# A change to a kernel

A Trainium2 kernel in Tile. Each change is traced through the code before it is run; then its result is given, and at the end why.

## The inputs

From the reference program:

~~~python
D_MODEL = 2048
BATCH = 1
SEQ = 512
DEPTH = 1
D_MIX = D_MODEL
NSA_HEADS = 16
NSA_KV_GROUPS = 4
NSA_REP = NSA_HEADS // NSA_KV_GROUPS
HEAD_DIM = 64
NSA_WIDTH = NSA_HEADS * HEAD_DIM
GMLP_WIDTH = D_MIX - NSA_WIDTH
GMLP_GROUPS = 8
GMLP_GROUP_DIM = GMLP_WIDTH // GMLP_GROUPS
GMLP_CHUNK = 128
CMP_BLOCK = 32
CMP_STRIDE = 16
CMP_HIDDEN = 256
SEL_BLOCK = 64
SEL_TOPK = 16
WINDOW = 512
Q_BLOCK = 128
N_BRANCH = 3
Q_COLS = NSA_WIDTH
KV_COLS = NSA_KV_GROUPS * HEAD_DIM
GATE_COLS = NSA_HEADS * N_BRANCH
IN_COLS = Q_COLS + 6 * KV_COLS + GATE_COLS + 2 * GMLP_WIDTH
D_FF = 5632
CONV_WIDTH = 3
NORM_EPS = 1e-6
LN_EPS = 1e-5
NEG_BIG = -1e30
SEL_BIG = 1e9
kernel_name = "hybrid_nsa_gmlp_convffn"
_drawn_inputs = setup_inputs
def setup_inputs(seed: int = 0) -> dict:
    key = jax.random.key(seed)
    ks = jax.random.split(key, 18)
    f32 = jnp.float32
    nrm = lambda k, shape, s: jax.random.normal(k, shape, f32) * s
    return {
        "x": nrm(ks[0], (BATCH, SEQ, D_MODEL), 1.0),
        "attn_norm_w": 1.0 + nrm(ks[1], (D_MODEL,), 0.02),
        "w_in": nrm(ks[2], (D_MODEL, IN_COLS), D_MODEL ** -0.5),
        "q_norm_w": 1.0 + nrm(ks[3], (HEAD_DIM,), 0.02),
        "k_norm_w": 1.0 + nrm(ks[4], (N_BRANCH, HEAD_DIM), 0.02),
        "cmp_pos": nrm(ks[5], (2, CMP_BLOCK, HEAD_DIM), 0.1),
        "cmp_w1": nrm(ks[6], (2, CMP_BLOCK * HEAD_DIM, CMP_HIDDEN), (CMP_BLOCK * HEAD_DIM) ** -0.5),
        "cmp_w2": nrm(ks[7], (2, CMP_HIDDEN, HEAD_DIM), CMP_HIDDEN ** -0.5),
        "gmlp_ln_w": 1.0 + nrm(ks[8], (GMLP_WIDTH,), 0.02),
        "gmlp_ln_b": nrm(ks[9], (GMLP_WIDTH,), 0.02),
        "spatial_w": nrm(ks[10], (GMLP_GROUPS, GMLP_CHUNK, GMLP_CHUNK), 0.5 * GMLP_CHUNK ** -0.5),
        "spatial_b": 1.0 + nrm(ks[11], (GMLP_GROUPS, GMLP_CHUNK), 0.1),
        "w_out": nrm(ks[12], (D_MIX, D_MODEL), D_MIX ** -0.5),
        "ffn_norm_w": 1.0 + nrm(ks[13], (D_MODEL,), 0.02),
        "w_up": nrm(ks[14], (D_MODEL, 2 * D_FF), D_MODEL ** -0.5),
        "conv_w": nrm(ks[15], (CONV_WIDTH, 2 * D_FF), CONV_WIDTH ** -0.5),
        "conv_b": nrm(ks[16], (2 * D_FF,), 0.02),
        "w_down": nrm(ks[17], (D_FF, D_MODEL), D_FF ** -0.5),
    }
def setup_inputs(seed=0):
    import zlib
    import numpy as np
    out = dict(_drawn_inputs(seed))
    spreads = {}
    factors = {'attn_norm_w': 4.316,
     'q_norm_w': 8.0,
     'k_norm_w': 8.0,
     'gmlp_ln_w': 8.0,
     'gmlp_ln_b': 8.0,
     'ffn_norm_w': 4.065,
     'conv_b': 4.262}
    for name, (base, spread) in spreads.items():
        noise = np.random.default_rng([zlib.crc32(name.encode()), seed]).standard_normal(out[name].shape)
        drawn = base * np.exp(spread * noise) if base else spread * noise
        out[name] = jnp.asarray(drawn.astype(out[name].dtype))
    for name, factor in factors.items():
        out[name] = (out[name] * factor).astype(out[name].dtype)
    return out
~~~

## The kernel

This version passes the check below.

~~~python
from contextlib import ExitStack
import numpy as np
import concourse.bass as bass
import concourse.tile as tile
from concourse import mybir
from concourse.masks import make_identity
from concourse._compat import with_exitstack
F32 = mybir.dt.float32
F32R = mybir.dt.float32r
I32 = mybir.dt.int32
AF = mybir.ActivationFunctionType
ALU = mybir.AluOpType
PSUM = bass.MemoryType.PSUM
DRAM = bass.MemoryType.DRAM
P = 128
T = 512
D = 2048
KT = D // P
NH, NG, R, DH = 16, 4, 4, 64
NCMP, CS, CB = 31, 16, 32
FF = 5632
FT = FF // P
NEG = -1e34
FLOOR = -1e31
SLOPES = np.power(2.0, -8.0 * np.arange(1, NH + 1) / NH).astype(np.float32)
S1, S2, S3 = 368, 320, 384
START = 8
LAG = 0
PARTS = {3: (0, 1, 2, 3, 3), 5: (0, 1, 3, 4, 5), 7: (0, 1, 3, 5, 7), 9: (0, 1, 4, 7, 9)}
WLO = (2, 5)
QUOTA = ((3, 3, 1, 1),) * 5
CHUNKS = (12, 12, 10, 10)
@with_exitstack
def layer(ctx: ExitStack, tc: tile.TileContext, xT, xtok, anw, fnw, w_kc, w_zv, w_zu, w_s1, w_s2, w_s3,
          w_q, cw1, cw2, cpos, qnw, knw, lnw, lnb, spw, spb, woa, wob, wu, wd, cv, dtab, ctab, out):
    nc = tc.nc
    V, A, G, TE = nc.vector, nc.scalar, nc.gpsimd, nc.tensor
    def pool(name, bufs=1, side=None, **kw):
        return tc.tile_pool(name=name, bufs=bufs, side=side, reuse_waits="tile", **kw)
    const = ctx.enter_context(pool("const"))
    ctx_b = ExitStack()
    ctx_g = ExitStack()
    acst = ctx_b.enter_context(pool("acst", side="right"))
    ident = const.tile([P, P], F32, name="ident")
    make_identity(nc, ident)
    ones = const.tile([P, 1], F32, name="ones")
    V.memset(ones, 1.0)
    anw_s = acst.tile([P, KT], F32, name="anw_s")
    G.dma_start(anw_s, anw)
    warm = const.tile([P, 1], F32, name="warm")
    A.activation(warm, ones, AF.Gelu_apprx_tanh)
    fnw_s = const.tile([P, KT], F32, name="fnw_s")
    G.dma_start(fnw_s, fnw)
    cv_s = const.tile([P, 2 * FT, 4], F32, name="cv_s")
    G.dma_start(cv_s, cv)
    qnw_s = acst.tile([P, NH, DH], F32, name="qnw_s")
    G.dma_start(qnw_s[:, 0], qnw.to_broadcast([P, DH]))
    for h in range(NH - 1, -1, -1):
        G.tensor_scalar(qnw_s[:, h], qnw_s[:, 0], float(np.float32(DH ** -0.5 / float(SLOPES[h]))), None, op0=ALU.mult)
    dist = acst.tile([P, T], F32, name="dist")
    G.dma_start(dist, dtab)
    cdist = acst.tile([P, 4, 32], F32, name="cdist")
    G.dma_start(cdist, ctab)
    knw_s = acst.tile([P, 3, DH], F32, name="knw_s")
    for i in range(3):
        G.dma_start(knw_s[:, i], knw[i:i + 1].to_broadcast([P, DH]))
    cpos_s = acst.tile([P, 2, 16], F32, name="cpos_s")
    G.dma_start(cpos_s, cpos)
    gates = acst.tile([P, 4, 48], F32, name="gates")
    rstd = const.tile([P, 4], F32, name="rstd")
    rrow = const.tile([P, T], F32, name="rrow")
    small = ctx.enter_context(pool("small", 2))
    def rsqrt(dst, x):
        n = x.free_size() if hasattr(x, "free_size") else x.shape[-1]
        t = small.tile([P, 32], F32, tag="nt", name="nt")[:, :n]
        ti = small.tile([P, 32], I32, tag="nti", name="nti")[:, :n]
        y = small.tile([P, 32], F32, tag="ny", name="ny")[:, :n]
        V.tensor_scalar(ti, x.bitcast(I32), 1, None, op0=ALU.logical_shift_right)
        V.tensor_scalar(y.bitcast(I32), ti, -1.0, float(0x5F3759DF), op0=ALU.mult, op1=ALU.add)
        for i in range(3):
            V.tensor_tensor(t, x, y, op=ALU.mult)
            V.tensor_tensor(t, t, y, op=ALU.mult)
            V.tensor_scalar(t, t, -0.5, 1.5, op0=ALU.mult, op1=ALU.add)
            V.tensor_tensor(y if i < 2 else dst, y, t, op=ALU.mult)
    def mean_rsqrt(dst, ss, n, eps):
        m = small.tile([P, 32], F32, tag="nm", name="nm")[:, :ss.shape[-1]]
        V.tensor_scalar(m, ss, 1.0 / n, eps, op0=ALU.mult, op1=ALU.add)
        rsqrt(dst, m)
    wraw = ctx.enter_context(pool("wraw", 3))
    wsp = ctx.enter_context(pool("wsp", 3))
    chunks = []
    for j in range(8):
        chunks.append((w_kc[j], 1024))
    for p, n in ((0, 6), (1, 2)):
        for j in range(n):
            chunks.append((w_zv[p, j], 1024))
        for j in range(4):
            chunks.append((cw1[p, j], 1024))
        for j in range(n, 8):
            chunks.append((w_zv[p, j], 1024))
    for p in range(2):
        for j in range(8):
            chunks.append((w_zu[p, j], 1024))
    for p in range(2):
        for j in range(8):
            chunks.append((w_q[p, j], 1024))
    for w, n in ((w_s1, S1), (w_s2, S2), (w_s3, S3)):
        for j in range(8):
            chunks.append((w[j], 2 * n))
    for f in range(16):
        chunks.append((wob[f], 1024))
    for p in range(4):
        for j in range(4):
            chunks.append((woa[p, j], 1024))
    f0 = 0
    for c in CHUNKS:
        for p in range(f0 // 2, (f0 + c) // 2):
            for j in range(8):
                chunks.append((wu[p, j], 1024))
        for p in range(4):
            for j in range(f0 // 2, (f0 + c) // 2):
                chunks.append((wd[p, j], 1024))
        f0 += c
    raws, splits = [], []
    st = {"i": 0}
    def load_next(parts=1):
        if len(raws) < len(chunks):
            ap, n = chunks[len(raws)]
            t = wraw.tile([P, 1024], F32, tag="wraw", name="wraw")[:, :n]
            for i in range(parts):
                s = slice(n * i // parts, n * (i + 1) // parts)
                nc.sync.dma_start(t[:, s], ap[:, s])
            raws.append((t, n))
    def split_part(t, n, hi, lo, j, parts, eng):
        s = slice(n * j // parts, n * (j + 1) // parts)
        A.copy(hi[:, s], t[:, s])
        eng.tensor_tensor(lo[:, s], t[:, s], hi[:, s].bitcast(F32), op=ALU.subtract)
    def split_next(parts=0):
        i = len(splits)
        if i < len(chunks):
            while len(raws) < min(i + 2, len(chunks)):
                load_next()
            t, n = raws[i]
            hi = wsp.tile([P, 1024], F32R, tag="whi", name="whi")[:, :n]
            lo = wsp.tile([P, 1024], F32R, tag="wlo", name="wlo")[:, :n]
            if not parts:
                parts = 2 if i == 0 else 1
                for j in range(parts):
                    split_part(t, n, hi, lo, j, parts, V)
            splits.append((hi, lo))
            return t, n, hi, lo
    def next_w():
        i = st["i"]
        st["i"] += 1
        while len(splits) < min(i + 2, len(chunks)):
            split_next()
        return splits[i]
    pend = []
    def later(n, fn, *a):
        pend.append([n, fn, a])
    def tick():
        for e in list(pend):
            e[0] -= 1
            if e[0] <= 0:
                pend.remove(e)
                e[1](*e[2])
    def mm3(o, ah, al, bh, bl, start, stop):
        TE.matmul(o, ah, bh, start=start, stop=False)
        TE.matmul(o, ah, bl, start=False, stop=False)
        TE.matmul(o, al, bh, start=False, stop=stop)
    def panel_fm(banks, hs, nk, hook=None):
        for j in range(nk // 2):
            hi, lo = next_w()
            for c in range(4):
                for k in range(2):
                    kt = 2 * j + k
                    w = slice(k * 512 + c * 128, k * 512 + c * 128 + 128)
                    mm3(banks[c], hi[:, w], lo[:, w], hs[kt][0], hs[kt][1], kt == 0, kt == nk - 1)
            if hook:
                hook(j)
            tick()
    def panel_tm(banks, hs, n, hook=None):
        for j in range(8):
            hi, lo = next_w()
            for t in range(4):
                s = slice(t * 128, t * 128 + 128)
                for k in range(2):
                    kt = 2 * j + k
                    w = slice(k * n, k * n + n)
                    o = banks[t][:, :n]
                    TE.matmul(o, hs[kt][0][:, s], hi[:, w], start=kt == 0, stop=False)
                    TE.matmul(o, hs[kt][0][:, s], lo[:, w], start=False, stop=False)
                    TE.matmul(o, hs[kt][1][:, s], hi[:, w], start=False, stop=kt == 15)
            if hook:
                hook(j)
            tick()
    def split(dh, dl, x, eng=None):
        A.copy(dh, x)
        (eng or V).tensor_tensor(dl, x, dh.bitcast(F32), op=ALU.subtract)
    KC = [acst.tile([P, P], F32R, name=f"kc{i}") for i in range(2)]
    VC = acst.tile([32, NG, P], F32R, name="vc")
    dram = ctx.enter_context(pool("dram", space=DRAM))
    QD = [dram.tile([P, R, T], F32R, name=f"qd{g}") for g in range(NG)]
    KD = [dram.tile([P, NG, 4, 2, P], F32R, name=f"kd{i}") for i in range(2)]
    VD = [dram.tile([P, 1024], F32R, name=f"vd{g}") for g in range(NG)]
    AD = [dram.tile([P, 4, 4, P], F32R, name=f"ad{g}") for g in range(NG)]
    with pool("h") as hp, \
            pool("pan", space=PSUM) as pan, \
            pool("mis", 4, space=PSUM) as mis:
        def newpanel():
            return [pan.tile([P, T], F32, tag=f"pb{i}", name=f"pb{i}") for i in range(4)]
        def row_bcast():
            b = pan.tile([P, T], F32, tag="pb3", name="rowb")
            for t in range(4):
                TE.transpose(b[:, t * 128:(t + 1) * 128], rstd[:, t:t + 1].to_broadcast([P, P]), ident)
            A.copy(rrow, b)
        H = []
        for k in range(KT):
            H.append((hp.tile([P, T], F32R, name=f"hh{k}"), hp.tile([P, T], F32R, name=f"hl{k}")))
        gm = ExitStack()
        gm1 = gm.enter_context(pool("gm1"))
        v_s = gm1.tile([P, 4, 1024], F32, name="v_s")
        vsum = gm1.tile([P, 2, 4], F32, name="vsum")
        with pool("cmp") as cp, pool("xin", 3) as xin:
            banks = [mis.tile([P, T], F32, tag="misc", name=f"kv{i}") for i in range(4)]
            ssq = cp.tile([P, 4, 2], F32, name="ssq")
            def load_x(j):
                x2 = xin.tile([P, 2, T], F32, tag="x2", name="x2")
                for k in range(2):
                    nc.sync.dma_start(x2[:, k], xT[j, :, k * T:(k + 1) * T])
                    if j == 0 and k == 0:
                        load_next(2)
                if j == 0:
                    load_next()
                for k in range(2):
                    kt = 2 * j + k
                    A.activation(H[kt][0], x2[:, k], AF.Copy, scale=anw_s[:, kt:kt + 1])
                    V.scalar_tensor_tensor(H[kt][1], x2[:, k], anw_s[:, kt:kt + 1], H[kt][0].bitcast(F32),
                                           op0=ALU.mult, op1=ALU.subtract)
            def sumsq(i):
                t, hf = divmod(i, 2)
                xt = xin.tile([P, 1024], F32, tag="xt", name="xt", bufs=2)
                G.dma_start(xt, xtok[t * 128:(t + 1) * 128, hf * 1024:(hf + 1) * 1024])
                A.activation(xt, xt, AF.Square, accum_out=ssq[:, t, hf:hf + 1])
            load_x(0)
            load_x(1)
            def hook(j):
                if j + 2 < 8:
                    load_x(j + 2)
                sumsq(j)
            panel_fm(banks, H, KT, hook)
            BLK = [None, None]
            z = cp.tile([P, 16 * NG], F32, name="z")
            V.memset(z, 0.0)
            def blocks(v, banks):
                bh = cp.tile([P, 16, NG, 32], F32R, tag="bh", name="bh", bufs=2)
                bl = cp.tile([P, 16, NG, 32], F32R, tag="bl", name="bl", bufs=2)
                for b in (bh, bl):
                    V.tensor_copy(b[:, :, :, 31], z.rearrange("p (a b) -> p a b", a=16))
                for f in range(2):
                    raw = cp.tile([P, T], F32, tag="raw", name="raw", bufs=2)
                    V.tensor_tensor(raw, banks[2 * v + f], rrow, op=ALU.mult)
                    for gp in range(2):
                        g = 2 * f + gp
                        rg = cp.tile([P, T], F32, tag="rg", name="rg", bufs=2)
                        src = raw[gp * 64:(gp + 1) * 64]
                        A.copy(rg[0:64], src)
                        A.copy(rg[64:128, :T - 1], src[:, 1:])
                        rv = rg.rearrange("p (n l s) -> p l n s", l=CS // 2, s=2)
                        bt = cp.tile([P, 2, 8, 31], F32, tag="bt", name="bt")
                        for i in range(2):
                            V.tensor_tensor(bt[:, i], rv[:, :, i:i + NCMP, 0],
                                            cpos_s[:, v, 8 * i:8 * i + 8].rearrange("p (l o) -> p l o", o=1)
                                            .to_broadcast([P, 8, NCMP]), op=ALU.add)
                        bt = bt.rearrange("p i l n -> p (i l) n")
                        A.copy(bh[:, :, g, :31], bt)
                        V.tensor_tensor(bl[:, :, g, :31], bt, bh[:, :, g, :31].bitcast(F32), op=ALU.subtract)
                BLK[v] = bh, bl
            def stat():
                s4 = small.tile([P, 4], F32, name="s4")
                V.tensor_tensor(s4, ssq[:, :, 0], ssq[:, :, 1], op=ALU.add)
                mean_rsqrt(rstd, s4, D, 1e-6)
            stat()
            row_bcast()
            for v in range(2):
                later(1 + v, blocks, v, banks)
            def compress(v):
                bh, bl = BLK[v]
                o = mis.tile([P, T], F32, tag="misc", name="co")[:, :256]
                for j in range(4):
                    hi, lo = next_w()
                    for k in range(4):
                        l2 = 4 * j + k
                        w = slice(k * 256, k * 256 + 256)
                        ah = bh[:, l2].rearrange("p g n -> p (g n)")
                        al = bl[:, l2].rearrange("p g n -> p (g n)")
                        TE.matmul(o, ah, hi[:, w], start=l2 == 0, stop=False)
                        TE.matmul(o, ah, lo[:, w], start=False, stop=False)
                        TE.matmul(o, al, hi[:, w], start=False, stop=l2 == 15)
                ge = cp.tile([P, 256], F32, tag="ge", name="ge", bufs=2)
                A.activation(ge, o, AF.Gelu_apprx_tanh)
                w2 = cp.tile([P, 2, DH], F32, tag="w2", name="w2")
                G.dma_start(w2, cw2[v].rearrange("p (k d) -> p k d", k=2))
                w2h = cp.tile([P, 2, DH], F32R, tag="w2h", name="w2h", bufs=2)
                w2l = cp.tile([P, 2, DH], F32R, tag="w2l", name="w2l", bufs=2)
                split(w2h, w2l, w2)
                later(1, compress2, v, ge, w2h, w2l)
            def compress2(v, ge, w2h, w2l):
                tb = mis.tile([P, T], F32, tag="misc", name="ct")
                for k in range(2):
                    TE.transpose(tb[:, k * 128:(k + 1) * 128], ge[:, k * 128:(k + 1) * 128], ident)
                gh = cp.tile([P, 256], F32R, tag="gh", name="gh")
                gl = cp.tile([P, 256], F32R, tag="gl", name="gl")
                split(gh, gl, tb[:, :256])
                later(1, compress3, v, gh, gl, w2h, w2l)
            def compress3(v, gh, gl, w2h, w2l):
                o2 = mis.tile([P, T], F32, tag="misc", name="co2")[:, :DH]
                for k in range(2):
                    s = slice(k * 128, k * 128 + 128)
                    TE.matmul(o2, gh[:, s], w2h[:, k], start=k == 0, stop=False)
                    TE.matmul(o2, gh[:, s], w2l[:, k], start=False, stop=False)
                    TE.matmul(o2, gl[:, s], w2h[:, k], start=False, stop=k == 1)
                if v == 0:
                    cs = small.tile([P, 1], F32, name="cs")
                    sq = cp.tile([P, DH], F32, tag="sq", name="sq")
                    A.activation(sq, o2, AF.Square, accum_out=cs)
                    cr = small.tile([P, 1], F32, name="cr")
                    mean_rsqrt(cr, cs, DH, 1e-6)
                    kd = cp.tile([P, 2, DH], F32, tag="kd", name="kd")
                    for i in range(2):
                        V.scalar_tensor_tensor(kd[:, i], o2, cr, knw_s[:, 0], op0=ALU.mult, op1=ALU.mult)
                    later(1, compress4, kd)
                else:
                    vt = cp.tile([P, P], F32R, tag="vt", name="vt")
                    split(vt[:, :DH], vt[:, DH:], o2)
                    for g in range(NG):
                        A.copy(VC[:, g], vt[g * 32:(g + 1) * 32].bitcast(F32))
            def compress4(kd):
                tk = mis.tile([P, T], F32, tag="misc", name="ctk")[:, :P]
                TE.transpose(tk, kd.rearrange("p a d -> p (a d)"), ident)
                split(KC[0], KC[1], tk)
            for p in range(2):
                banks = newpanel()
                panel_tm(banks, H, 512, lambda j: compress(p) if j == (5, 1)[p] else None)
                for t in range(4):
                    A.activation(v_s[:, t, p * 512:(p + 1) * 512], banks[t], AF.Gelu_apprx_tanh,
                                 scale=rstd[:, t:t + 1], accum_out=vsum[:, p, t:t + 1])
        bp = ctx_g.enter_context(pool("b", side="right"))
        BB = [[bp.tile([P, T], F32R, name=f"bb{f}_{i}") for i in range(2)] for f in range(8)]
        with pool("ln") as gp:
            lnw_s = gp.tile([P, 1024], F32, name="lnw_s")
            G.dma_start(lnw_s, lnw.to_broadcast([P, 1024]))
            lnb_s = gp.tile([P, 1024], F32, name="lnb_s")
            G.dma_start(lnb_s, lnb.to_broadcast([P, 1024]))
            mu = gp.tile([P, 4], F32, name="mu")
            nmu = gp.tile([P, 4], F32, name="nmu")
            vss = gp.tile([P, 4], F32, name="vss")
            vr = gp.tile([P, 4], F32, name="vr")
            V.tensor_tensor(mu, vsum[:, 0], vsum[:, 1], op=ALU.add)
            V.tensor_scalar(nmu, mu, -1.0 / 1024, None, op0=ALU.mult)
            V.tensor_scalar(mu, mu, 1.0 / 1024, None, op0=ALU.mult)
            for t in range(4):
                jk = gp.tile([P, 1024], F32, tag="jk", name="jk")
                A.activation(jk, v_s[:, t], AF.Square, bias=nmu[:, t:t + 1], accum_out=vss[:, t:t + 1])
            mean_rsqrt(vr, vss, 1024, 1e-5)
            for t in range(4):
                V.tensor_scalar(v_s[:, t], v_s[:, t], mu[:, t:t + 1], vr[:, t:t + 1], op0=ALU.subtract,
                                op1=ALU.mult)
                V.tensor_tensor(v_s[:, t], v_s[:, t], lnw_s, op=ALU.mult)
                V.tensor_tensor(v_s[:, t], v_s[:, t], lnb_s, op=ALU.add)
        with pool("gm2") as gp:
            spb_s = gp.tile([P, 8, P], F32, name="spb_s")
            G.dma_start(spb_s.rearrange("p g t -> p (g t)"), spb.to_broadcast([P, 1024]))
            wth = gp.tile([P, 8, P], F32R, name="wth")
            wtl = gp.tile([P, 8, P], F32R, name="wtl")
            for i in range(2):
                gs = slice(4 * i, 4 * i + 4)
                wt = gp.tile([P, 4, P], F32, tag="wt", name="wt")
                G.dma_start(wt, spw[:, gs])
                G.affine_select(out=wt, in_=wt, pattern=[[0, 4], [1, P]], compare_op=ALU.is_ge, fill=0.0, base=0,
                                channel_multiplier=-1)
                split(wth[:, gs], wtl[:, gs], wt)
            vmix = gp.tile([P, 8, T], F32, name="vmix")
            def mix(g):
                vh = gp.tile([P, 4, P], F32R, tag="vh", name="vh", bufs=2)
                vl = gp.tile([P, 4, P], F32R, tag="vl", name="vl", bufs=2)
                split(vh, vl, v_s[:, :, g * 128:(g + 1) * 128])
                o = mis.tile([P, T], F32, tag="misc", name="mo")
                for n in range(4):
                    mm3(o[:, n * 128:(n + 1) * 128], vh[:, n], vl[:, n], wth[:, g], wtl[:, g], True, True)
                V.tensor_tensor(vmix[:, g].rearrange("p (n t) -> p n t", n=4), o.rearrange("p (n t) -> p n t", n=4),
                                spb_s[:, g:g + 1].to_broadcast([P, 4, P]), op=ALU.add)
            for p in range(2):
                banks = newpanel()
                def hook(j):
                    if p == 0 and j >= 4:
                        mix(2 * (j - 4))
                        mix(2 * (j - 4) + 1)
                panel_fm(banks, H, KT, hook)
                for c in range(4):
                    f = 4 * p + c
                    u = gp.tile([P, T], F32, tag="u", name="u", bufs=2)
                    V.tensor_tensor(u, banks[c], rrow, op=ALU.mult)
                    A.activation(u, u, AF.Gelu_apprx_tanh)
                    V.tensor_tensor(u, u, vmix[:, f], op=ALU.mult)
                    split(BB[f][0], BB[f][1], u)
        gm.close()
        def heads_norm(y, n, w):
            x, sq = y[:, :, 1], y[:, :, 0]
            ss = small.tile([P, 32], F32, tag="hss", name="hss")[:, :n]
            V.tensor_tensor(sq, x, x, op=ALU.mult)
            V.tensor_reduce(ss, sq, axis=mybir.AxisListType.X, op=ALU.add)
            r = small.tile([P, 32], F32, tag="hr", name="hr")[:, :n]
            mean_rsqrt(r, ss, DH, 1e-6)
            V.tensor_tensor(x, x, r.rearrange("p (n o) -> p n o", o=1).to_broadcast([P, n, DH]), op=ALU.mult)
            V.tensor_tensor(x, x, w, op=ALU.mult)
        def evac(tk, banks, n):
            ys = []
            for t in range(4):
                y = tk.tile([P, n, 2, DH], F32, tag="y", name="y", bufs=4)
                A.activation(y[:, :, 1], banks[t][:, :n * DH].rearrange("p (h d) -> p h d", d=DH), AF.Copy,
                             scale=rstd[:, t:t + 1])
                ys.append(y)
            return ys
        grp0 = ctx_g.enter_context(pool("grp0", side="right"))
        def group_tiles(pl):
            return (pl.tile([P, R, T], F32R, tag="qt", name="qt"),
                    [pl.tile([P, 32 + 1024], F32R, tag=f"k{i}", name=f"k{i}") for i in range(2)],
                    pl.tile([P, 4, 2, P], F32R, tag="vt", name="vt"))
        def load_q(g, t):
            G.dma_start(t[0], QD[g])
        def load_k(g, t):
            for i in range(2):
                G.tensor_copy(t[1][i][:, :32], KC[i][:, g * 32:(g + 1) * 32].bitcast(F32))
                G.dma_start(t[1][i][:, 32:], KD[i][:, g].rearrange("p k b c -> p (k b c)"))
        def load_v(g, t):
            G.dma_start(t[2].rearrange("p k b c -> p (k b c)"), VD[g])
        first = group_tiles(grp0)
        first_k = [t[:, 32:].rearrange("p (k b c) -> p k b c", b=2, c=P) for t in first[1]]
        for i in range(2):
            G.tensor_copy(first[1][i][:, :32], KC[i][:, :32].bitcast(F32))
        with pool("tokq") as tk:
            def queries(q, t, p):
                heads_norm(q, 8, qnw_s[:, p * 8:p * 8 + 8])
                A.copy(q[:, :, 0].bitcast(F32R), q[:, :, 1])
                V.tensor_tensor(q[:, :, 1], q[:, :, 1], q[:, :, 0], op=ALU.subtract)
            def queries_t(q, t, p):
                for gl in range(2):
                    o = mis.tile([P, T], F32, tag="misc", name="qo")
                    for r in range(R):
                        TE.transpose(o[:, r * 128:(r + 1) * 128], q[:, gl * 4 + r].rearrange("p a d -> p (a d)"),
                                     ident)
                    g = 2 * p + gl
                    dst = first[0][:, :, t * 128:(t + 1) * 128] if g == 0 else tk.tile([P, R, P], F32R, tag="qs",
                                                                                     name="qs", bufs=4)
                    ov = o.rearrange("p (r c) -> p r c", r=R)
                    if gl:
                        A.copy(dst, ov)
                    else:
                        V.tensor_copy(dst, ov)
                    if g:
                        nc.sync.dma_start(QD[g][:, :, t * 128:(t + 1) * 128].bitcast(F32), dst.bitcast(F32))
            for p in range(2):
                banks = newpanel()
                panel_tm(banks, H, 512)
                for t, y in enumerate(evac(tk, banks, 8)):
                    later(t + 1, queries, y, t, p)
                    later(t + 3, queries_t, y, t, p)
            banks = newpanel()
            panel_tm(banks, H, S1)
        with pool("tok") as tk:
            ys = evac(tk, banks, NG)
            tk.tile([P, 2048], F32, name="pad")
            VT = tk.tile([P, NG - 1, 4, 2, P], F32R, name="vt")
            def vsplit(t, src, g0, n, br):
                s = src.rearrange("p (g d) -> p g d", d=DH)
                if g0 == 0:
                    vsplit1(t, first[2][:, t, br:br + 1], s[:, :1])
                    g0, n, s = 1, n - 1, s[:, 1:]
                if n:
                    vsplit1(t, VT[:, g0 - 1:g0 - 1 + n, t, br], s)
            def vsplit1(t, dst, s):
                A.activation(dst[:, :, :DH], s, AF.Copy, scale=rstd[:, t:t + 1])
                V.scalar_tensor_tensor(dst[:, :, DH:], s, rstd[:, t:t + 1], dst[:, :, :DH].bitcast(F32),
                                       op0=ALU.mult, op1=ALU.subtract)
            def keys(kd, t, br):
                heads_norm(kd, NG, knw_s[:, 1 + br:2 + br].to_broadcast([P, NG, DH]))
                A.copy(kd[:, :, 0], kd[:, :, 1])
            def keys_t(kd, t, br):
                o = mis.tile([P, T], F32, tag="misc", name="ko")
                for g in range(NG):
                    TE.transpose(o[:, g * 128:(g + 1) * 128], kd[:, g].rearrange("p a d -> p (a d)"), ident)
                kh, kl = [tk.tile([P, NG, P], F32R, tag=f"ks{i}", name=f"ks{i}", bufs=2) for i in range(2)]
                split(kh, kl, o.rearrange("p (g c) -> p g c", g=NG))
                for i, k in enumerate((kh, kl)):
                    G.dma_start(KD[i][:, 1:, t, br], k[:, 1:])
                    G.tensor_copy(first_k[i][:, t, br], k[:, 0].bitcast(F32))
            for t, y in enumerate(ys):
                later(t + 1, keys, y, t, 0)
                later(t + 3, keys_t, y, t, 0)
            for t in range(4):
                A.activation(gates[:, t], banks[t][:, 256:304], AF.Copy, scale=rstd[:, t:t + 1])
                vsplit(t, banks[t][:, 304:368], 0, 1, 0)
            A.activation(gates, gates, AF.Tanh, scale=0.5)
            V.tensor_scalar(gates, gates, 0.5, 0.5, op0=ALU.mult, op1=ALU.add)
            banks = newpanel()
            panel_tm(banks, H, S2)
            for t, y in enumerate(evac(tk, banks, NG)):
                later(t + 1, keys, y, t, 1)
                later(t + 3, keys_t, y, t, 1)
            for t in range(4):
                vsplit(t, banks[t][:, 256:320], 1, 1, 0)
            banks = newpanel()
            panel_tm(banks, H, S3)
            for t in range(4):
                vsplit(t, banks[t][:, 0:128], 2, 2, 0)
                vsplit(t, banks[t][:, 128:384], 0, 4, 1)
            for g in range(1, NG):
                G.dma_start(VD[g], VT[:, g - 1].rearrange("p k b c -> p (k b c)"))
    res_p = ctx.enter_context(pool("res"))
    X1 = [res_p.tile([P, T], F32, name=f"x1_{f}") for f in range(KT)]
    with pool("att") as ap, pool("ps_s", 2, space=PSUM) as pss, pool("ps_t", 2, space=PSUM) as pst, \
            pool("ps_o", 1, space=PSUM) as pso, pool("ps_f", 1, space=PSUM) as psf:
        def load_group(g):
            t = group_tiles(ap if g % 2 else grp0)
            load_q(g, t)
            load_k(g, t)
            load_v(g, t)
            return t
        class Unit:
            def __init__(self, g, qb, grp):
                self.g, self.qb, self.grp = g, qb, grp
                self.nk = (qb + 1) * 128
                self.qs = slice(qb * 128, qb * 128 + 128)
            def start(self):
                self.mx = ap.tile([P, R, 3], F32, tag="mx", name="mx", bufs=2)
                self.sm = ap.tile([P, 3, R], F32, tag="sm", name="sm", bufs=2)
                self.pc = ap.tile([P, R, 32], F32, tag="pcs", name="pcs", bufs=2)
                self.pb = [ap.tile([P, R, T], F32, tag="pb", name="pb", bufs=4)[:, :, :self.nk] for _ in range(2)]
            def scores(self, r):
                qt, kt, vt = self.grp
                self.s = s = pss.tile([P, 2 * T], F32, tag="s", name="s")
                q = qt[:, r, self.qs]
                if self.qb == 3:
                    if r == 0:
                        self.sc = pst.tile([P, T], F32, tag="pt", name="sc")
                        for j in range(R):
                            for i in range(2):
                                TE.matmul(self.sc[:, j * 32:(j + 1) * 32], qt[:, j, self.qs], kt[i][:, :32],
                                          start=i == 0, stop=i == 1)
                    parts = ((0, 32, 544), (512, 544, 1056))
                else:
                    parts = ((224, 0, 288), (512, 288, 32 + 2 * self.nk))[:1 + (self.qb > 0)]
                for c, k0, k1 in parts:
                    for i in range(2):
                        TE.matmul(s[:, c:c + k1 - k0], q, kt[i][:, k0:k1], start=i == 0, stop=i == 1)
            def soft_cmp(self, r, s):
                V.tensor_tensor_reduce(out=self.pc[:, r], in0=s, in1=cdist[:, self.qb],
                                       scale=-float(SLOPES[self.g * 4 + r]), scalar=-FLOOR, op0=ALU.add, op1=ALU.min,
                                       accum_out=self.mx[:, r, 2:3])
            def soft(self, r):
                slope, mx = -float(SLOPES[self.g * 4 + r]), self.mx[:, r]
                c0 = 0 if self.qb == 3 else 256
                sv = self.s[:, c0:c0 + 2 * self.nk].rearrange("p (k r c) -> p k r c", r=2, c=128)
                dv = dist[:, T - self.nk:].rearrange("p (k c) -> p k c", c=128)
                if self.qb < 3:
                    self.soft_cmp(r, self.s[:, 224:256])
                elif r == 0:
                    for j in range(R):
                        self.soft_cmp(j, self.sc[:, j * 32:(j + 1) * 32])
                for br in range(2):
                    V.tensor_tensor_reduce(out=self.pb[br][:, r].rearrange("p (k c) -> p k c", c=128), in0=sv[:, :, br],
                                           in1=dv, scale=slope, scalar=3e38, op0=ALU.add, op1=ALU.min,
                                           accum_out=mx[:, br:br + 1])
            def exp(self, r):
                pb, mx = self.pb, self.mx[:, r]
                for br in range(2):
                    A.activation(pb[br][:, r], pb[br][:, r], AF.Exp, bias=mx[:, br:br + 1], scale=-1.0,
                                 accum_out=self.sm[:, 1 + br, r:r + 1])
            def soft_c(self):
                V.tensor_tensor(self.pc, self.mx[:, :, 2:3].to_broadcast([P, R, 32]), self.pc, op=ALU.subtract)
                A.activation(self.pc, self.pc, AF.Exp)
            def norm(self):
                g, qb, sm, pc = self.g, self.qb, self.sm, self.pc
                V.tensor_reduce(sm[:, 0], pc, axis=mybir.AxisListType.X, op=ALU.add)
                V.tensor_scalar(sm, sm, 1e-30, None, op0=ALU.max)
                V.reciprocal(sm, sm)
                V.tensor_tensor(sm, sm, gates[:, qb, g * 12:(g + 1) * 12].rearrange("p (r b) -> p b r", b=3),
                                op=ALU.mult)
                V.tensor_tensor(pc, pc, sm[:, 0].rearrange("p (r o) -> p r o", o=1).to_broadcast([P, R, 32]),
                                op=ALU.mult)
                for k in range(qb + 1):
                    for br in range(2):
                        t = self.pb[br][:, :, k * 128:(k + 1) * 128]
                        G.tensor_tensor(t, t, sm[:, 1 + br].rearrange("p (r o) -> p r o", o=1).to_broadcast([P, R, P]),
                                        op=ALU.mult)
                self.todo = [(32, [pc[:, r] for r in range(R)], VC[:, g])]
                for k in range(qb + 1):
                    for br in range(2):
                        self.todo.append((P, [self.pb[br][:, r, k * 128:(k + 1) * 128] for r in range(R)],
                                          self.grp[2][:, k, br]))
            def part(self, i):
                c = PARTS[len(self.todo)]
                return range(c[i], c[i + 1])
            def flip(self, i):
                rows, srcs, vw = self.todo[i]
                pt = pst.tile([P, T], F32, tag="pt", name="pt")
                for r in range(R):
                    TE.transpose(pt[:rows, r * 128:(r + 1) * 128], srcs[r], ident)
                ph = ap.tile([P, T], F32R, tag="ph", name="ph", bufs=3)
                pl = ap.tile([P, T], F32R, tag="pl", name="pl", bufs=3)
                split(ph[:rows], pl[:rows], pt[:rows])
                self.todo[i] = rows, ph, pl, vw
            def values(self, i):
                rows, ph, pl, vw = self.todo[i]
                if i == 0:
                    self.o = pso.tile([P, T], F32, tag="o", name="o")
                TE.matmul(self.o, vw, ph[:rows], start=i == 0, stop=False)
                TE.matmul(self.o, vw, pl[:rows], start=False, stop=i == len(self.todo) - 1)
            def fold1(self):
                self.fo = ap.tile([P, T], F32, tag="fo", name="fo")
                A.copy(self.fo[64:128], self.o[64:128])
            def fold2(self):
                self.af = af = ap.tile([P, 2, P], F32, tag="af", name="af")
                ov = self.o.rearrange("p (f r c) -> p f r c", f=2, r=2)
                fv = self.fo.rearrange("p (f r c) -> p f r c", f=2, r=2)
                for r in range(2):
                    V.tensor_tensor(af[r * 64:(r + 1) * 64], ov[0:64, :, r], fv[64:128, :, r], op=ALU.add)
            def fold3(self):
                at = ap.tile([P, 4, P], F32R, tag="at", name="at", bufs=1)
                split(at[:, 0:2], at[:, 2:4], self.af)
                nc.sync.dma_start(AD[self.g][:, :, self.qb].bitcast(F32), at.bitcast(F32))
        def filler():
            for f in range(KT):
                nc.sync.dma_start(X1[f], xT[f // 2, :, (f % 2) * T:(f % 2 + 1) * T])
                bank = psf.tile([P, T], F32, tag="f", name="f")
                hi, lo = splits[st["i"]]
                st["i"] += 1
                nxt = split_next(2)
                for k in range(8):
                    if k in WLO:
                        split_part(*nxt, WLO.index(k), 2, V if f == KT - 1 else G)
                    w = slice(k * 128, k * 128 + 128)
                    mm3(bank, hi[:, w], lo[:, w], BB[k][0], BB[k][1], k == 0, k == 7)
                    yield (X1[f], bank) if k == 7 else None
        fill = filler()
        def add(x):
            if x:
                V.tensor_tensor(x[0], x[1], x[0], op=ALU.add)
        wait = []
        def values(n):
            while len(wait) > n:
                o, i = wait.pop(0)
                o.values(i)
        def slot(u, r, n):
            cur, done = unit(u), unit(u - 2)
            old, part = (done, 3) if r == 0 else (unit(u - 1), r - 1)
            items = list(old.part(part)) if old else []
            def flip():
                if items:
                    values(2)
                    wait.append((old, items[0]))
                    old.flip(items.pop(0))
            if r == 1 and done:
                values(0)
                done.fold1()
            elif r != 1:
                flip()
            if cur:
                if r == 0:
                    cur.start()
                cur.scores(r)
            last = (cur, r - 1) if r else (unit(u - 1), 3)
            if last[0]:
                last[0].exp(last[1])
            for j in range(max(n, 1)):
                x = next(fill, None) if n else None
                ripe = len(wait)
                if j == 0:
                    if cur:
                        cur.soft(r)
                        if r == 3:
                            cur.soft_c()
                    if r == 0 and unit(u - 1):
                        unit(u - 1).norm()
                    if r == 1 and done:
                        done.fold2()
                    if r == 2 and done:
                        done.fold3()
                add(x)
                if r != 1:
                    values(LAG if ripe else 9)
                    flip()
            while items:
                flip()
        def unit(u):
            return U[u] if 0 <= u < len(U) else None
        units = [(g, qb) for g in range(NG) for qb in range(4)]
        grps = [first] + [None] * 3
        U = []
        while len(splits) < st["i"] + 2:
            split_next()
        with tc.manual_schedule(engines={mybir.EngineType.SP, mybir.EngineType.PE, mybir.EngineType.DVE, mybir.EngineType.Activation}):
            for _ in range(START):
                add(next(fill))
            for u in range(len(units) + 2):
                if u < len(units):
                    g, qb = units[u]
                    U.append(Unit(g, qb, grps[g]))
                for r in range(R if u <= len(units) else 3):
                    slot(u, r, QUOTA[min(u % 4 if u < 16 else 4, 4)][r])
                    if u < len(units) and qb == 1 and r == 2 and g + 1 < NG:
                        grps[g + 1] = load_group(g + 1)
            for x in fill:
                add(x)
    ctx_g.close()
    sacc = ctx.enter_context(pool("sacc")).tile([P, T], F32, name="sacc")
    with pool("ps1", 2, space=PSUM) as pan:
        def newpanel():
            return [pan.tile([P, T], F32, tag=f"pb{i}", name=f"pb{i}") for i in range(4)]
        xw = ctx.enter_context(pool("xw"))
        XW = [[xw.tile([P, T], F32R, name=f"x{i}{k}") for i in "hl"] for k in range(KT)]
        def ffn_in(k):
            xh, xl = XW[k]
            A.activation(xh, X1[k], AF.Copy, scale=fnw_s[:, k:k + 1])
            V.scalar_tensor_tensor(xl, X1[k], fnw_s[:, k:k + 1], xh.bitcast(F32), op0=ALU.mult, op1=ALU.subtract)
        with ctx_b, pool("a", side="right") as apool, pool("sq", 2) as sp:
            CAT = []
            for g in range(NG):
                t = apool.tile([P, 4, T], F32R, name=f"a{g}")
                G.dma_start(t.rearrange("p a t -> p (a t)"), AD[g].rearrange("p a b c -> p (a b c)"))
                for f in range(2):
                    CAT.append((t[:, f], t[:, 2 + f]))
            for p in range(4):
                banks = newpanel()
                panel_fm(banks, CAT, 8)
                for c in range(4):
                    f = 4 * p + c
                    V.tensor_tensor(X1[f], banks[c], X1[f], op=ALU.add)
                    if f == 0:
                        A.activation(sacc, X1[f], AF.Square)
                    else:
                        sq = sp.tile([P, T], F32, tag="sq", name="sq")
                        A.activation(sq, X1[f], AF.Square)
                        G.tensor_tensor(sacc, sacc, sq, op=ALU.add)
                    ffn_in(f)
        with pool("g", 12) as gpool, pool("cv") as cvp:
            def rstd2(j):
                if j == 4:
                    b = pan.tile([P, T], F32, tag="pb0", name="sb")
                    for t in range(4):
                        TE.matmul(b[:, t:t + 1], sacc[:, t * 128:(t + 1) * 128], ones, start=True, stop=True)
                    mean_rsqrt(rstd, b[:, :4], D, 1e-6)
                if j == 6:
                    b = pan.tile([P, T], F32, tag="pb0", name="sb2")
                    for t in range(4):
                        TE.transpose(b[:, t * 128:(t + 1) * 128], rstd[:, t:t + 1].to_broadcast([P, P]), ident)
                    A.copy(rrow, b)
            HN = [cvp.tile([P, 2 + T], F32, name=f"hn{i}") for i in range(4)]
            for t in HN:
                V.memset(t[:, 0:2], 0.0)
            f0 = 0
            for ci, c in enumerate(CHUNKS):
                GT = []
                for p in range(f0 // 2, (f0 + c) // 2):
                    banks = newpanel()
                    panel_fm(banks, XW, KT, rstd2 if p == 0 else None)
                    for i in range(2):
                        f = 2 * p + i
                        y = []
                        for half in range(2):
                            w = cv_s[:, half * FT + f]
                            hn = HN[2 * i + half]
                            V.tensor_tensor(hn[:, 2:], banks[2 * i + half], rrow, op=ALU.mult)
                            a = cvp.tile([P, T], F32, tag="ya", name="ya", bufs=3)
                            A.activation(a, hn[:, 2:], AF.Identity, scale=w[:, 2:3], bias=w[:, 3:4])
                            V.scalar_tensor_tensor(a, hn[:, 1:1 + T], w[:, 1:2], a, op0=ALU.mult, op1=ALU.add)
                            V.scalar_tensor_tensor(a, hn[:, 0:T], w[:, 0:1], a, op0=ALU.mult, op1=ALU.add)
                            y.append(a)
                        A.activation(y[0], y[0], AF.Silu)
                        V.tensor_tensor(y[0], y[0], y[1], op=ALU.mult)
                        gh = gpool.tile([P, T], F32R, tag="gh", name="gh")
                        gl = gpool.tile([P, T], F32R, tag="gl", name="gl")
                        split(gh, gl, y[0])
                        GT.append((gh, gl))
                for p in range(4):
                    banks = newpanel()
                    panel_fm(banks, GT, c)
                    for i in range(4):
                        f = 4 * p + i
                        V.tensor_tensor(X1[f], banks[i], X1[f], op=ALU.add)
                        if ci == len(CHUNKS) - 1:
                            nc.sync.dma_start(out[f], X1[f])
                f0 += c
def _distance_tables():
    d = np.arange(128)[:, None] + 384 - np.arange(T)[None, :]
    t = np.arange(T).reshape(4, 128, 1).transpose(1, 0, 2)
    n = np.arange(32)
    c = t - (n * CS + 15.5)
    ok = (n * CS + CB - 1 <= t) & (n < NCMP)
    return np.where(d >= 0, -d, NEG).astype(np.float32), np.where(ok, -c, NEG).astype(np.float32)
def _layout(i):
    def panels(w, n):
        k, m = w.shape
        return w.reshape(k // 256, 2, P, m // n, n).transpose(3, 0, 2, 1, 4).reshape(m // n, k // 256, P, 2 * n)
    f = {k: np.asarray(v) for k, v in i.items()}
    x = f["x"][0]
    w = f["w_in"]
    z = {}
    z["xT"] = panels(np.ascontiguousarray(x.T), T)[0]
    z["xtok"] = x
    z["anw"] = f["attn_norm_w"].reshape(KT, P).T
    z["fnw"] = f["ffn_norm_w"].reshape(KT, P).T
    q, kc, vc, ks, vs, kw, vw, gt, zz = np.split(w, [1024, 1280, 1536, 1792, 2048, 2304, 2560, 2608], axis=1)
    z["w_kc"] = panels(np.concatenate([kc, vc], 1), 512)[0]
    z["w_zv"] = panels(zz[:, 1024:], 512)
    z["w_zu"] = panels(zz[:, :1024], 512)
    z["w_s1"] = panels(np.concatenate([ks, gt, vs[:, :64]], 1), S1)[0]
    z["w_s2"] = panels(np.concatenate([kw, vs[:, 64:128]], 1), S2)[0]
    z["w_s3"] = panels(np.concatenate([vs[:, 128:], vw], 1), S3)[0]
    z["w_q"] = panels(q, 512)
    z["cw1"] = f["cmp_w1"].reshape(2, 4, 4, P, 256).transpose(0, 1, 3, 2, 4).reshape(2, 4, P, 1024)
    z["cw2"] = f["cmp_w2"].reshape(2, 2, P, DH).transpose(0, 2, 1, 3).reshape(2, P, 2 * DH)
    z["cpos"] = f["cmp_pos"].reshape(2, 16, P).transpose(2, 0, 1)
    z["qnw"] = f["q_norm_w"].reshape(1, DH)
    z["knw"] = f["k_norm_w"]
    z["lnw"] = f["gmlp_ln_w"].reshape(1, 1024)
    z["lnb"] = f["gmlp_ln_b"].reshape(1, 1024)
    z["spw"] = f["spatial_w"].transpose(2, 0, 1)
    z["spb"] = f["spatial_b"].reshape(1, 1024)
    z["woa"] = panels(f["w_out"][:1024], 512)
    z["wob"] = f["w_out"][1024:].reshape(8, P, KT, P).transpose(2, 1, 0, 3).reshape(KT, P, 1024)
    up = f["w_up"].reshape(D, 2, FT // 2, 2, P).transpose(0, 2, 3, 1, 4).reshape(D, 2 * FF)
    z["wu"] = panels(up, 512)
    z["wd"] = panels(f["w_down"], 512)
    z["cv"] = np.concatenate([f["conv_w"], f["conv_b"][None]], 0).reshape(4, 2 * FT, P).transpose(2, 1, 0)
    z["dtab"], z["ctab"] = _distance_tables()
    return z
_INS = ["xT", "xtok", "anw", "fnw", "w_kc", "w_zv", "w_zu", "w_s1", "w_s2", "w_s3", "w_q", "cw1", "cw2", "cpos",
        "qnw", "knw", "lnw", "lnb", "spw", "spb", "woa", "wob", "wu", "wd", "cv", "dtab", "ctab"]
def build(nc, shapes):
    args = [nc.dram_tensor(f"in_{n}_dram", shapes[n], F32, kind="ExternalInput").ap() for n in _INS]
    args.append(nc.dram_tensor("out_0_dram", (KT, P, T), F32, kind="ExternalOutput").ap())
    with tile.TileContext(nc) as tc:
        layer(tc, *args)
def kernel(**inputs):
    import concourse.bacc as _bacc
    from concourse.bass_utils import run_bass_kernel_spmd as _run
    nc = _bacc.Bacc("TRN2", target_bir_lowering=False, num_devices=1)
    z = {k: np.ascontiguousarray(v) for k, v in _layout(inputs).items()}
    build(nc, {k: v.shape for k, v in z.items()})
    r = _run(nc, [{f"in_{n}_dram": z[n] for n in _INS}], core_ids=[0])
    o = r.results[0]["out_0_dram"]
    return np.ascontiguousarray(o.reshape(D, T).T).reshape(1, T, D)
~~~

## The check

Each version is built for the chip and then run in the instruction-level simulator with its race detector on. The run must end, and the outputs must be finite and agree with the reference within bounds. A version can fail by a data race, a semaphore race, a deadlock, NaN or inf, wrong values, a read of memory that it has not written, or a refusal by the build. The simulator fills memory that was never written with NaN and refuses most reads of bytes that still belong to an earlier tile. Tile gives a tile its slot at its first write; tiles of one tag take their slots in the order in which the code first writes them, while other ready work may be reordered; a deadlock over slots is found when the kernel is built. The race detector takes semaphore waits and drains, with what follows from them, as order. Queue order serves between TensorE's matmuls and transposes, except in the row-tile case below; on another engine it does not order a compute instruction's write after an earlier compute instruction's read, whatever the distance. It also counts as data races, when nothing orders them, two engines on one PSUM bank and 32-partition quadrant, reads included; two matmuls from different row tiles of one tiling mode into one bank and quadrant; and two Pool instructions in which different Q7 cores both read or both write the same 16 partitions, the cores being counted from each operand's start partition. A wait on an engine's compute instruction covers its earlier compute instructions. Most reads of SBUF or PSUM bytes last written under another tensor's name are refused, padding included.

## Change 1, to the kernel above

~~~diff
--- before.py
+++ after.py
@@ -713,7 +713,12 @@
                         grps[g + 1] = load_group(g + 1)
             for x in fill:
                 add(x)
-    ctx_g.close()
+        ct = group_tiles(grp0)
+        CAT = [(ct[0][:, 0], ct[0][:, 2]), (ct[0][:, 1], ct[0][:, 3]),
+               (ct[1][0][:, :T], ct[1][1][:, :T]), (ct[1][0][:, T:2 * T], ct[1][1][:, T:2 * T])] + BB[:4]
+        for i, (h, l) in enumerate(CAT):
+            G.dma_start(h, AD[i // 2][:, i % 2].rearrange("p b c -> p (b c)"))
+            G.dma_start(l, AD[i // 2][:, 2 + i % 2].rearrange("p b c -> p (b c)"))
     sacc = ctx.enter_context(pool("sacc")).tile([P, T], F32, name="sacc")
     with pool("ps1", 2, space=PSUM) as pan:
         def newpanel():
@@ -724,13 +729,7 @@
             xh, xl = XW[k]
             A.activation(xh, X1[k], AF.Copy, scale=fnw_s[:, k:k + 1])
             V.scalar_tensor_tensor(xl, X1[k], fnw_s[:, k:k + 1], xh.bitcast(F32), op0=ALU.mult, op1=ALU.subtract)
-        with ctx_b, pool("a", side="right") as apool, pool("sq", 2) as sp:
-            CAT = []
-            for g in range(NG):
-                t = apool.tile([P, 4, T], F32R, name=f"a{g}")
-                G.dma_start(t.rearrange("p a t -> p (a t)"), AD[g].rearrange("p a b c -> p (a b c)"))
-                for f in range(2):
-                    CAT.append((t[:, f], t[:, 2 + f]))
+        with ctx_b, ctx_g, pool("sq", 2) as sp:
             for p in range(4):
                 banks = newpanel()
                 panel_fm(banks, CAT, 8)
~~~

### Trace

1. The hunks, in order.
   - Hunk 1 removes `ctx_g.close()`. Inside the `att` block, after `manual_schedule`, it adds `ct = group_tiles(grp0)` (tags `qt`, `k0`, `k1`, `vt`), an eight-pair `CAT` over `ct[0]`, `ct[1]` and `BB[:4]`, and sixteen `G.dma_start` reads of `AD[0..3]`.
   - Hunk 2 drops pool `a` with its four `[P,4,T]` tiles and its loads, and enters `with ctx_b, ctx_g, pool("sq", 2)`. PSUM is untouched.

2. Data mapping. `fold3` fills `at[:, 0:2]` with hi and `at[:, 2:4]` with lo, and stores to `AD[g][:, :, qb]`, so dim 1 of AD is (hi f0, hi f1, lo f0, lo f1). The old list held `(t[:, f], t[:, 2 + f])` at index 2g+f.
   - i=0 now reads `AD[0][:, 0]` and `AD[0][:, 2]`.
   - i=3 reads `AD[1][:, 1]` and `AD[1][:, 3]`.
   - i=7 reads `AD[3][:, 1]` and `AD[3][:, 3]`.
   
   Each flattens (b c) to 4·128 = 512 columns in token order. The same pairs arrive in the same order.

3. Destinations. `ct[0]` is `[P, R, T]`. Index pairs (0,2) and (1,3) take all four rows once each. `ct[1][i]` has 1056 columns, and 0..512 and 512..1024 lie inside it without overlap. `BB[:4]` is a list of two-tile lists, so `for i, (h, l)` unpacks and list concatenation is legal. Later `hs[kt][0]` indexes tuples and lists alike. No destination repeats among the sixteen.

4. Do the DMAs suit their queue? Source and destination are float32r. The Trainium skill's DMA page says a float32r destination counts as a cast and needs the GpSimd queue, and `G` issues all sixteen. The destinations start at partition 0, span 128 partitions and have contiguous rows.

5. Can overwriting BB[0..3] spoil the filler? Filler reads `BB[k][0], BB[k][1]` for k=0..7 on each of 16 trips. `for x in fill: add(x)` exhausts it before the DMAs appear in the code. Tile tracks accesses to these same tile objects, so each DMA takes a semaphore wait on TensorE for the last read (f=15). Nothing later wants gMLP data in BB: the `wob` product is already in X1 by then. That suspicion closes.

6. Can `ct` get its slots? `load_group` picks `grp0` for even g. The `grp0` tiles are therefore `first` (g=0), group 2 and then `ct`, at one buffer per tag. Group 2's last readers are the `scores` of unit 11 and its `values`, which run around u=13. `ct`'s first writes are traced after u=17. The release needs only those reads, and no reader of group 2 depends on a `ct` write. Group 3 lives in `ap`. The `vt` tile of `ct` is never written, hence takes no slot and waits on nothing. No cycle.

7. Are AD reads ordered after AD writes? Each AD slice crosses four SP stores (qb 0..3). The last unit's `fold3` is issued at u=17, r=2, before the new DMAs in code. The DRAM tile's read-after-write is tracked by Tile with full-count waits. The reads may start early for g=0, which is harmless since its stores are awaited.

8. Who writes the bytes the matmuls read? `panel_fm(banks, CAT, 8)` reads hi and lo of kt 0..7, 512 columns each. All were written by the sixteen DMAs under `ct`'s or `bb`'s own names. Columns 1024..1055 of the k tiles stay unwritten and unread. The old contents of group 2 are not touched under the `ct` name.

9. Pool nesting. Right-side order of opening is `acst` (ctx_b), `b`, `grp0` (both ctx_g). The new `with` leaves in the order `sq`, `ctx_g` (`grp0`, then `b`), `ctx_b` (`acst`). That is last-in first-out on the right. `sq` sits on the left above `xw` and leaves first. An ExitStack filled earlier may be entered later, as ctx_b already was.

10. Space. Removing `a` frees 32768 bytes, but `b` (16·2048 = 32768) and `grp0` (8192+2·4224+4096 = 20736) now persist, so the sum is needed in bytes per partition.
    - Left base: const 512+32+32+64+1408+32+2048 = 4128. small 2·864 = 1728. wraw 12288. wsp 24576. Together 42720.
    - Left during the output projection: + res 32768 + sacc 2048 + xw 65536 + sq 4096 = 147168.
    - Right: acst 64+4096+2048+512+768+128+768+1024+2048 = 11456. With b and grp0: 64960.
    - Total 212128, against 208 KiB = 212992.
    
    That is 864 bytes of margin, and the exact limit is only approximate on the SBUF page, so a calibration is needed.

11. Calibration by the attention phase, which built before. Left is 42720 + 32768 = 75488, plus ap: group tiles 20736, mx 128, sm 128, pcs 1024, pb 32768, ph/pl 12288, fo 2048, af 1024, at 2048 = 72192. Left is 147680, with the identical right side of 64960, total 212640. The new phase stands 512 bytes below a peak that already fits, so the allocation closes without knowing the exact limit.

12. After the block, `g` (49152) and `cv` (8320+6144) open on a left base of 143072, reaching 206688, and so cover bytes of `b`, `grp0` and `acst`. All three pools are closed by then, and the releases of `b` and `grp0` depend on the last TensorE reads of `CAT`. The first writers of `hn` or `gh` wait for the earlier users of their own bytes (`reuse_waits="tile"`). The projection matmuls never wait on `g` or `cv`, so the order is one-way.

13. Removed waits. `a` used to wait for the users of the bytes held by `b`, which it took over. That duty is replaced by the BB write-after-read waits and the `ct` slot wait (steps 5 and 6). `sacc` and `xw` still overlay `att` after that pool closes, and `ct` and BB are on the right, outside that overlay. The neighbouring Pool work (`split_part` on G, `sacc` adds) touches other tiles. PSUM moves from the att pools to `ps1` as before.

14. Weighing. The riskiest new access is the DMA into `BB[0..3]` while TensorE may still be in the last filler trip. Exhausting `fill` before the DMAs, with dependencies on the same tiles, closes it. The tightest quantity is space, closed by the 212640-byte attention peak. No fault is left standing, so the forecast is a pass.

Verdict before the run: it passes the check (chance of passing: 91 in 100).

### Result

The version passed the check.

## Why change 1 passed

A near version deadlocked:

~~~text
DeadlockException: Deadlock detected!
Tile k0_5030 (needed by I-5034, InstTensorCopy from kernel.py::434) is waiting for a slot of tag 'k0' (without tag= or offset=, a tile's tag is its name) of pool 'grp0' (bufs=1); all of that tag's slots are held by k0_2134.
Tile k1_5031 (needed by I-5036, InstTensorCopy from kernel.py::434) is waiting for a slot of tag 'k1' (without tag= or offset=, a tile's tag is its name) of pool 'grp0' (bufs=1); all of that tag's slots are held by k1_2135.
[cut]
~~~

From that version to this one:

~~~diff
--- before.py
+++ after.py
@@ -714,6 +714,7 @@
             for x in fill:
                 add(x)
-        CAT = [(first[0][:, 0], first[0][:, 2]), (first[0][:, 1], first[0][:, 3]),
-               (first[1][0][:, :T], first[1][1][:, :T]), (first[1][0][:, T:2 * T], first[1][1][:, T:2 * T])] + BB[:4]
+        ct = group_tiles(grp0)
+        CAT = [(ct[0][:, 0], ct[0][:, 2]), (ct[0][:, 1], ct[0][:, 3]),
+               (ct[1][0][:, :T], ct[1][1][:, :T]), (ct[1][0][:, T:2 * T], ct[1][1][:, T:2 * T])] + BB[:4]
         for i, (h, l) in enumerate(CAT):
             G.dma_start(h, AD[i // 2][:, i % 2].rearrange("p b c -> p (b c)"))
~~~

The easiest place to break is the choice of tile that receives the attention output. Pool `grp0` has one buffer per tag, and group 2 must take its slots between `first` and the output projection.

The near version kept `first` as the target: `(first[1][0][:, :T], first[1][1][:, :T])`. A tile's release depends on all its accessors, so `first` then lived until the late `G.dma_start(h, ...)` writes and the `panel_fm(banks, CAT, 8)` reads. Group 2's `load_k` copy, `G.tensor_copy(t[1][i][:, :32], ...)`, needs that slot, while the projection comes after group 2's attention and reads its output from `AD[2]`. The message shows the wait: `k0_5030` and `k1_5031`, needed by `InstTensorCopy`, wait on `k0_2134` and `k1_2135`. These are `first[1]`: in the near version `group_tiles(grp0)` is called only for `first` and for group 2.

Here `ct = group_tiles(grp0)` makes new tiles, first written after every unit. `first` ends with group 0's readers, group 2 takes the slots, and `ct` follows. The deciding rule, release only after all accessors with slots taken at first write, comes from the stated Tile behaviour; the message confirms who holds and who waits.

The trace in hindsight. The forecast was right. Step 6 decided it: it lists `first`, group 2 and `ct` as the three holders of `grp0` slots and finds no reader of group 2 that depends on a `ct` write. The recounted sums stand: 212128 bytes in the projection phase, 212640 in attention, 206688 on the left in the FFN. Step 14 ranks the `BB[0..3]` overwrite as the riskiest access, whereas the near run points at the slot order of step 6. The pass settles the fit in space, the reads of `AD` after their stores, the late entry of `ctx_g` and the overwrite of `BB[:4]`. No step rested on left-out lines.

To carry over. When a change reuses on-chip tiles of a one-buffer tag for later data, check whether it extends the old tile's accessors past the point where another tile of that tag must be written; a new tile whose first write comes after that user avoids the cycle.
